# A change to a kernel

A Trainium2 kernel in raw Bass. Each change is traced through the code before it is run; then its result is given, and at the end why.

## The inputs

From the reference program:

~~~python
D_MODEL = 1024
BATCH = 1
SEQ = 256
DEPTH = 2
MEM_LEN = 256
EPS = 1e-6
N_EVEN = (DEPTH + 1) // 2
N_ODD = DEPTH // 2
MLSTM_HEADS = 4
MLSTM_DQK = 64
MLSTM_DV = 128
MLSTM_CHUNK = 64
GATE_SOFTCAP = 15.0
SB_HEADS = 4
SB_DH = 128
SB_BLOCK = 128
GDN_HEADS = 8
GDN_DK = 128
GDN_DV = 128
GDN_CONV = 4
GDN_CHUNK = 64
XA_HEADS = 4
XA_DH = D_MODEL // XA_HEADS
D_FF = 4 * D_MODEL
ML_QK = MLSTM_HEADS * MLSTM_DQK
ML_V = MLSTM_HEADS * MLSTM_DV
SB_W = SB_HEADS * SB_DH
AB_SIZES = (ML_QK, ML_QK, ML_V, ML_V, MLSTM_HEADS, MLSTM_HEADS, SB_W, SB_W, SB_W)
AB_IN = sum(AB_SIZES)
AB_OUT = ML_V + SB_W
GDN_QK = GDN_HEADS * GDN_DK
GDN_VW = GDN_HEADS * GDN_DV
GDN_CONV_CH = 2 * GDN_QK + GDN_VW
C_SIZES = (GDN_CONV_CH, GDN_VW, GDN_HEADS, GDN_HEADS)
C_IN = sum(C_SIZES)
HEAD_DIM = 64
ROPE_DIM = HEAD_DIM // 4
ROPE_THETA = 500000.0
N_FOX_HEADS = 8
N_DSA_HEADS = 8
N_MOBA_HEADS = D_MODEL // HEAD_DIM
DSA_KV_RANK = 128
DSA_NOPE_DIM = HEAD_DIM - ROPE_DIM
DSA_V_DIM = HEAD_DIM
def setup_inputs(seed=0):
    out = dict(first_inputs(seed))
    for name, value in second_inputs(seed + 1).items():
        if name != "x":
            out[name + "_2"] = value
    return out
def setup_inputs(seed=0):
    import zlib
    import numpy as np
    out = dict(_drawn_inputs(seed))
    spreads = {}
    factors = {'ab_b_i': 8.0,
     'ab_head_gain': 5.139,
     'c_head_gain': 6.787,
     'xa_norm': 8.0,
     'mem_norm': 8.0,
     'attn_norm_2': 5.035,
     'ffn_norm_2': 4.976,
     'final_norm_2': 2.839,
     'g_ckv_2': 8.0,
     'conv_b_2': 8.0}
    for name, (base, spread) in spreads.items():
        noise = np.random.default_rng([zlib.crc32(name.encode()), seed]).standard_normal(out[name].shape)
        drawn = base * np.exp(spread * noise) if base else spread * noise
        out[name] = jnp.asarray(drawn.astype(out[name].dtype))
    for name, factor in factors.items():
        out[name] = (out[name] * factor).astype(out[name].dtype)
    return out
~~~

## The kernel

This version passes the check below. Parts that the changes do not touch are left out, as marked.

~~~python
from contextlib import ExitStack
import numpy as np
import concourse.bass as bass
from concourse import mybir
F32 = mybir.dt.float32
F32R = mybir.dt.float32r
I32 = mybir.dt.int32
ACT = mybir.ActivationFunctionType
ALU = mybir.AluOpType
AX = mybir.AxisListType.X
P = 128
T = 256
TT = T // P
D = 1024
C = D // P
EPS = 1e-6
BIG = 1e30
# ... lines 18 to 22 left out
BANKS = 4
ML_H, SB_H, GD_H, XA_H, FOX_H, DSA_H, IDX_H, MOBA_H = 4, 4, 8, 4, 8, 8, 4, 16
# ... lines 25 to 50 left out
CONSTS = {}
def _const_columns():
    at = 0
    for name, n in (("inv_freq", 1), ("eps", 1), ("zero", 1), ("ones", T), ("ident", P),
# ... lines 55 to 57 left out
        CONSTS[name] = (at, n)
        at += n
    return at
N_CONST = _const_columns()
SMALLS = {}
def _small_columns():
    at = 0
    for name, n in (("mix_norm", 2 * C), ("xa_norm", 2 * C), ("mem_norm", C), ("mlp_norm", 2 * C), ("final_norm", C),
# ... lines 66 to 72 stand in the diff
N_SMALL = _small_columns()
class Counts:
    def __init__(self, eng, sems):
        self.eng, self.sems, self.seen = eng, sems, {}
    def expect(self, name, n=1):
        self.seen[name] = self.seen.get(name, 0) + n
        return self.seen[name]
    def more(self, name, n=1):
        self.eng.wait_ge(self.sems(name), self.expect(name, n))
def build_program(nc, panels, consts_in, smalls_in, x_in, mem_in, pos_in, out):
    with ExitStack() as ctx:
        def sb(name, shape, dt=F32):
            return ctx.enter_context(nc.sbuf_tensor(name, shape, dt))
        sems = {}
        def sem(name):
            if name not in sems:
                sems[name] = ctx.enter_context(nc.semaphore(name))
            return sems[name]
# ... lines 91 to 103 left out
        scratch, mix_hi = sb_over("scratch", "mix_hi", [P, C, T], F32, F32R)
        mixT, mix_lo = sb_over("mixT", "mix_lo", [P, C, T], F32, F32R)
        WORK = 17208
        work, work_r = sb_over("work", "work_parts", [P, WORK], F32, F32R)
# ... lines 108 to 111 left out
        ps_act = ctx.enter_context(nc.psum_tensor("ps_act", [P, BANKS, 2 * T], F32))
        ps_dve = ctx.enter_context(nc.psum_tensor("ps_dve", [P, BANKS, 2 * T], F32))
        panel_here = [sem(f"panel_here{i}") for i in range(RING)]
        def const(name, rows=P):
            at, n = CONSTS[name]
            return consts[0:rows, at:at + n]
        def small(name, rows=P):
            at, n = SMALLS[name]
            return smalls[0:rows, at:at + n]
# ... lines 121 to 123 left out
        def area(at, *shape, of=None):
            n = int(np.prod(shape))
            assert at + n <= WORK, (at, shape)
            v = (of or work)[:, at:at + n]
            if len(shape) == 2:
                return v.rearrange("p (a b) -> p a b", b=shape[1])
            if len(shape) == 3:
                return v.rearrange("p (a b c) -> p a b c", b=shape[1], c=shape[2])
# ... lines 132 to 137 stand in the diff
        scores_sb = [area(SM + 512 * i, 2, T) for i in range(3)]
        probs_sb = [area(SM + 1536 + 512 * i, 2, T) for i in range(3)]
        probs_t = [area(SM + 3072 + 512 * i, 512) for i in range(2)]
        negmax = [area(SM + 4096 + 8 * i, 8) for i in range(3)]
# ... lines 142 to 162 left out
        gd_row = lambda i: mixT[0:GD_H, (4 + i) % C, :]
        qk_sq = [area(13312 + 512 * i, 2, T) for i in range(2)]
        conv_y = [sq[:, 2 * i:2 * i + 2, :] for i in range(4)]
        gd_gb = [scratch[:, 2 * i:2 * i + 2, :] for i in range(2)]
        gd_dec = [scratch[:, 4 + i, :].rearrange("p (c s) -> p c s", c=2) for i in range(2)]
        gd_eg = [scratch[:, 6, i * P:(i + 1) * P] for i in range(2)]
# ... lines 169 to 179 stand in the diff
        idx_r = [area(12032 + 512 * i, 2, T) for i in range(2)]
# ... lines 181 to 188 stand in the diff
        ff_gu = [area(11264 + 512 * i, 2, T) for i in range(4)]
        ff_y = [area(13312 + 256 * i, T) for i in range(4)]
        ff_s = [area(14336 + 256 * i, T) for i in range(4)]
        sel = const("sel", 8).rearrange("p (h c) -> p h c", h=8)
# ... lines 193 to 196 left out
        def _(sp):
# ... lines 198 to 210 left out
                    sp.wait_ge(sem("panels_used"), r * RING + (s + 1 - RING))
                    sp.dma_start(ring[:, s, :], panels[r * RING + s]).then_inc(panel_here[s], 16)
            for n in range(rounds * RING, N_PANELS):
                sp.wait_ge(sem("panels_used"), n + 1 - RING)
# ... lines 215 to 219 left out
        def _(pool):
            def low_part(s, n):
                pool.wait_ge(sem("hi_made"), n + 1)
                pool.tensor_tensor(ring_lo[:, s, :], ring[:, s, :], plain(ring_hi[:, s, :]),
                                   ALU.subtract).then_inc(sem("lo_made"), 1)
# ... lines 225 to 231 left out
        def _(pe):
            told = Counts(pe, sem)
            state = {"head": 0, "block": 0, "used": 0, "act": 0, "dve": 0}
            owner = {"act": [], "dve": []}
            def bank(who, freed_by):
                n = state[who]
                state[who] += 1
                if n >= BANKS:
                    name, value = owner[who][n - BANKS]
                    pe.wait_ge(sem(name), value)
                owner[who].append((freed_by, told.expect(freed_by)))
                return (ps_act if who == "act" else ps_dve)[:, n % BANKS, :]
            def mm(o, lhsT, rhs, start, stop, full=None):
                ins = pe.matmul(o, lhsT, rhs, start=start, stop=stop, skip_group_check=True)
                mark(ins, full)
# ... lines 247 to 250 left out
                    ins.then_inc(sem("panels_used"), 1)
                    state["used"] -= 1
            def flip(o, a, full=None):
                mark(pe.transpose(o, a, ident[0:a.shape[0], 0:a.shape[0]]), full)
# ... lines 255 to 265 left out
            def project(who, freed_by, src, k_chunks, m_tiles, need=None, skip=(), then=None, after=None):
                for m0 in range(0, m_tiles, 2):
                    o = bank(who, freed_by)
                    for m in range(m0, m0 + 2):
                        for k in range(k_chunks):
                            if need and m == 0:
                                need(k)
                            s, cols, ends = weights()
                            if m in skip:
                                state["used"] += ends
                                continue
                            last = k == k_chunks - 1 and (m == m0 + 1 or m + 1 in skip)
                            product(o[:, (m - m0) * T:(m - m0 + 1) * T], (ring_hi[:, s, cols], ring_lo[:, s, cols]),
                                    (src[0][:, k, :], src[1][:, k, :]), k == 0, k == k_chunks - 1,
                                    who if last else None, ends)
                    if then and m0 == 0:
                        then()
                    if after:
                        after(m0 // 2)
# ... lines 285 to 311 left out
            def pairs_of(name):
                def need(k):
                    if k % 2 == 0:
# ... lines 315 to 321 stand in the diff
                        scores(s, bank("dve", "smax"))
                    if 2 <= s < heads + 2:
                        h = s - 2
# ... lines 325 to 350 stand in the diff
                project_tokens("act", "mem_values", x_parts, 2)
                norm_sums(added=4)
                project_tokens("act", "mem_values", x_parts, 2)
                project("act", "act_out", x_parts, C, 8, need=pairs_of("normed"))
                pe.wait_ge(sem("act_out"), told.seen["act_out"])
                def scores(h, o):
                    for t in range(TT):
                        for c in range(2):
# ... lines 359 to 367 stand in the diff
                        then=lambda: norm_sums(added=4))
                project("dve", "resid", (h_hi, h_lo), FF // P, C, need=pairs_of("hidden"))
            def ffn():
                project("dve", "gate_up", x_parts, C, 2 * FF2_C, need=pairs_of("stream_parts"),
                        then=lambda: norm_sums(added=4))
                project("dve", "resid", (f_hi, f_lo), FF2_C, C, need=lambda k: told.more("ff_hidden"))
            def rotate(raw, at, made="act_out"):
                pe.wait_ge(sem(made), at)
# ... lines 376 to 378 left out
            def gates_ab():
                o = bank("dve", "gate_sums")
                w_if = small("w_if").rearrange("p (k c) -> p k c", k=C)
# ... lines 382 to 424 left out
            pe.wait_ge(sem("act_out"), sb_at)
# ... lines 426 to 437 left out
            pe.wait_ge(sem("act_out"), told.seen["act_out"])
# ... lines 439 to 455 left out
            project("dve", "resid", mix_parts, C, 8,
                    need=lambda k: told.more("mix_parts", 3 if k == 0 else 1) if k in (0, 2) else None)
# ... lines 458 to 482 left out
            for half in range(2):
# ... lines 484 to 530 left out
                pe.wait_ge(sem("t_ready"), told.seen["t_ready"])
                at = {}
# ... lines 533 to 537 left out
                for hh in range(HALF):
                    pe.wait_ge(sem("act_out"), at[hh])
# ... lines 540 to 542 left out
                for hh in range(HALF):
                    pe.wait_ge(sem("act_out"), at[hh])
# ... lines 545 to 548 left out
                for hh in range(HALF):
                    h = half * HALF + hh
                    pe.wait_ge(sem("act_out"), at[hh])
# ... lines 552 to 555 left out
                for g in range(2):
                    pe.wait_ge(sem("osq"), told.seen["osq"] - 2 + 2 * g)
# ... lines 558 to 565 left out
            def gates_even():
                o = bank("dve", "gate_sums")
                w_fi = small("w_fi").rearrange("p (k c) -> p k c", k=C)
# ... lines 569 to 580 left out
            pe.wait_ge(sem("act_out"), ckv_at)
            mm(bank("act", "rstd")[:, 0:T], ones, sq[:, 0, :], True, True, "act")
            project("act", "act_out", x_parts, C, 4)
            dq_at = told.seen["act_out"]
            pe.wait_ge(sem("roped"), told.seen["roped"])
            for t in range(TT):
                for i in range(2):
                    o = bank("act", "idx_relu")
                    r = slice(64 * i, 64 * i + 64)
                    for g in range(2):
# ... lines 591 to 642 stand in the diff
            for n in range(8):
                rotate((mo_q if n < 4 else mo_k)[:, 2 * (n % 4):2 * (n % 4) + 2, :], n + 1, "moba_qk")
# ... lines 645 to 659 stand in the diff
        def _(act):
            told = Counts(act, sem)
            state = {"n": 0, "norm": 0, "split": 0}
            said, last = {}, []
            def tell(ins, name):
                said[name] = said.get(name, 0) + 1
                ins.then_inc(sem(name), 1)
                last[:] = [name]
            def settle():
                if last:
                    act.wait_ge(sem(last[0]), said[last[0]])
            def step(ins):
                tell(ins, "act_step")
                settle()
# ... lines 674 to 679 left out
            def take():
                n = state["n"]
                state["n"] += 1
                settle()
                act.wait_ge(sem("act_full"), n + 1)
                return ps_act[:, n % BANKS, :]
            def copy_out(dst, scale=1.0, name="act_out", cols=2 * T, func=ACT.Copy):
                src = take()[:, 0:cols]
                if len(dst.shape) == 3:
                    src = src.rearrange("p (a b) -> p a b", b=dst.shape[2])
                tell(act.activation(dst, src, func, scale=scale), name)
# ... lines 691 to 698 left out
            def rsqrt(cols, mean):
                log_exp()
                o = take()
                r = rstd[:, state["norm"] % 2, 0:cols]
                state["norm"] += 1
                m = meansq[:, (state["norm"] - 1) % 2, 0:cols]
# ... lines 705 to 727 stand in the diff
                step(act.activation(dst, dst, ACT.Exp, scale=-1.0))
                return act.activation(dst, dst, ACT.Ln, bias=1.0)
            def memory_keys(l, start, stop):
                for p in range(start, stop):
                    reach(f"xk{l}", 2 * p + 1)
                    copy_out(xk[:, 2 * p:2 * p + 2, :], name="mem_keys")
            def xa(l):
                for p in range(4):
                    reach(f"xv{l}", 2 * p + 1)
                    if p == 2:
                        rsqrt(T, 1.0 / D)
                    copy_out(xv[:, :, p * T:(p + 1) * T], name="mem_values")
                for p in range(4):
# ... lines 741 to 747 stand in the diff
                rsqrt(T, 1.0 / D)
                for m in range(0, FF // P, 2):
                    reach(f"w1_{l}", m + 1)
                    told.more("relu")
                    settle()
                    step(act.activation(hT[:, m:m + 2, :], hT[:, m:m + 2, :], ACT.Square))
                    tell(act.activation(h_hi[:, m:m + 2, :], hT[:, m:m + 2, :], ACT.Copy), "hidden_hi")
# ... lines 755 to 775 left out
            for p, (dst, scale) in enumerate(drains):
# ... lines 777 to 789 left out
            drains = [(ml_q, {}), (ml_k, {"scale": 64 ** -0.5})]
            drains += [(ml_v[:, :, p * T:(p + 1) * T], {}) for p in range(2)]
            drains += [(ml_gate[:, 2 * p:2 * p + 2, :], {}) for p in range(2)]
            for s in range(SB_H + 2):
# ... lines 794 to 806 left out
                if s <= SB_H:
                    reach("ab_in", 15 + 2 * s)
                    copy_out(drains[s + 1][0], **drains[s + 1][1])
# ... lines 810 to 813 left out
            for h in range(ML_H):
                told.more("ml_d")
                for j in range(2):
                    ins = act.activation(ml_w[h % 2][:, j, :], ml_d[h % 2][:, j, :], ACT.Exp,
                                         bias=ab_cols[:, 4 * j + h:4 * j + h + 1])
# ... lines 819 to 872 left out
            for half in range(2):
                for s in range(HALF + 1):
                    if s < HALF:
                        h = half * HALF + s
                        told.more("gb")
                        for c in range(2):
                            act.activation(gd_dec[h % 2][:, c, :], gd_dec[h % 2][:, c, :], ACT.Exp,
                                           bias=gd_cols[:, 4 + c, h:h + 1])
                        act.activation(gd_eg[h % 2], gd_gb[h % 2][:, 0, P:T], ACT.Exp)
                        settle()
                        tell(act.activation(gd_kc[h % 2], gd_cols[:, 0, h:h + 1], ACT.Exp, scale=-1.0,
                                       bias=gd_gb[h % 2][:, 0, P - 1:P]), "decays")
# ... lines 885 to 938 left out
            tell(act.activation(ev[:, EV_CKV, :], o[:, 0:T], ACT.Copy), "act_out")
            rsqrt(T, 1.0 / P)
            for p in range(2):
                reach("even_in", 2 * p + 7)
                copy_out(ev[:, EV_DQ + 2 * p:EV_DQ + 2 * p + 2, :], scale=0.125)
            reach("even_in", 10)
            for i in range(4):
# ... lines 946 to 952 stand in the diff
            for p in range(2):
                reach("even_in", 2 * p + 15)
# ... lines 955 to 969 stand in the diff
            rsqrt(T, 1.0 / D)
            told.more("norm_columns", TT)
            for p in range(4):
# ... lines 973 to 982 stand in the diff
        @block.vector
        def _(dve):
            told = Counts(dve, sem)
            state = {"n": 0, "norm": 0}
            said, last = {}, []
            def tell(ins, name):
                said[name] = said.get(name, 0) + 1
                ins.then_inc(sem(name), 1)
                last[:] = [name]
            def settle():
                if last:
                    dve.wait_ge(sem(last[0]), said[last[0]])
            def step(ins):
                tell(ins, "dve_step")
                settle()
            def take():
                n = state["n"]
                state["n"] += 1
                settle()
                dve.wait_ge(sem("dve_full"), n + 1)
                return ps_dve[:, n % BANKS, :]
# ... lines 1004 to 1012 left out
            def spread(ap, n):
                return ap.rearrange("p (a b) -> p a b", a=1).broadcast_to((ap.shape[0], n, ap.shape[1]))
# ... lines 1015 to 1049 left out
                    tell(dve.tensor_tensor(xT[:, c:c + 2, :], xT[:, c:c + 2, :], o, ALU.add), "resid")
# ... lines 1051 to 1062 left out
            def mix_parts(drained):
                for c in range(0, C, 2):
                    if drained[c // 2]:
                        told.more("mix_out", drained[c // 2])
                    in_parts(mix_hi, mix_lo, mixT, slice(c, c + 2), "mix_parts")
            def mix_half(p0):
                for c in (2 * p0, 2 * p0 + 2):
                    in_parts(mix_hi, mix_lo, mixT, slice(c, c + 2), "mix_parts")
# ... lines 1071 to 1084 stand in the diff
                    if s:
                        h = s - 1
# ... lines 1087 to 1094 stand in the diff
                o = pair(take())
                dve.tensor_tensor(rope_tmp, o, spread(sinT[:, :], 2), ALU.mult)
                step(dve.tensor_tensor(raw, raw, spread(cosT[:, :], 2), ALU.mult))
                tell(dve.tensor_tensor(raw, raw, rope_tmp, ALU.add), "roped")
            def causal_mask(name):
                return pair(const(name))
            xa_gain, mlp_gain, ffn_gain = small("xa_norm"), small("mlp_norm"), small("ffn_norm_2")
# ... lines 1102 to 1108 stand in the diff
                f = spread(factors(T), 2)
                for m in range(0, FF // P + 2, 2):
                    if m < FF // P:
                        o = pair(take())
                        tell(dve.scalar_tensor_tensor(hT[:, m:m + 2, :], o, 0.0, f, ALU.max, ALU.mult), "relu")
                    if m:
                        cs = slice(m - 2, m)
# ... lines 1116 to 1119 left out
            def ffn(l, gain, add):
                f = spread(factors(T), 2)
                w = small("conv_w_2").rearrange("p (l m j) -> p l m j", l=2, j=3)[:, l]
                bias = small("conv_b_2")[:, l * FF2_C:(l + 1) * FF2_C]
# ... lines 1124 to 1190 left out
            tell(dve.tensor_copy(ab_cols[:, 0:8], take()[:, 0:8]), "cols")
# ... lines 1192 to 1272 left out
            tell(dve.tensor_scalar(gd_cols[:, 4:6, :], gd_cols[:, 0:2, :], -1.0, None, ALU.mult), "cols")
# ... lines 1274 to 1334 left out
            renorm(xT, small("final_norm"), "renewed")
            norm(small("attn_norm_2")[:, 0:C])
            r = lambda i: ev_rows[0:FOX_H, i, :]
            o = take()
            dve.tensor_copy(iw, o[:, T:T + 8].rearrange("p (a b) -> p a b", b=4))
            tell(dve.tensor_scalar(r(1), o[0:FOX_H, 0:T], small("b_fox_f_2", FOX_H), None, ALU.add), "gate_sums")
# ... lines 1341 to 1347 stand in the diff
            tell(dve.scalar_tensor_tensor(ckv_n, ev[:, EV_CKV, :], small("g_ckv_2"), f, ALU.mult, ALU.mult), "ckv")
            causal = causal_mask("causal")
            for i in range(4):
# ... lines 1351 to 1362 left out
            step(dve.scalar_tensor_tensor(idx_acc, idx_acc, 0.0625, causal, ALU.mult, ALU.add))
            for _ in range(TOPK // 8):
                for t in range(TT):
                    ins = dve.max(top8[:, t, :], idx_acc[:, t, :])
                step(ins)
                for t in range(TT):
                    ins = dve.match_replace(idx_acc[:, t, :], top8[:, t, :], idx_acc[:, t, :], -3e38)
# ... lines 1370 to 1380 stand in the diff
            for t in range(TT):
                ins = dve.tensor_tensor_reduce(mo_diag, f[:, t * P:(t + 1) * P], ident, 1.0, 0.0, ALU.mult,
                                               ALU.add, mo_norm[:, t:t + 1])
                tell(ins, "norm_columns")
                settle()
            for n in range(8):
                raw = (mo_q if n < 4 else mo_k)[:, 2 * (n % 4):2 * (n % 4) + 2, :]
                tell(dve.scalar_tensor_tensor(raw, pair(take()), 0.125 if n < 4 else 1.0, spread(f, 2), ALU.mult,
# ... lines 1389 to 1396 stand in the diff
def blocks_of(w):
    k, m = w.shape
    return w.reshape(k // P, P, m // P, P).transpose(2, 0, 1, 3).reshape(-1, P, P)
def columns(a):
    a = np.asarray(a)
    return a.reshape(-1, P).T
def feature_major(a):
    return np.ascontiguousarray(a.T.reshape(C, P, T).transpose(1, 0, 2))
def weight_stream(i):
    wi, e = i["ab_w_in"][0], i["w_in_even_2"][0]
    at = np.cumsum([0, 256, 256, 512, 512, 4, 4, 512, 512, 512])
    mq, mk, mv, mo, _, _, sq_, sk, sv = (wi[:, at[n]:at[n + 1]] for n in range(9))
    at = np.cumsum([0, 512, 512, 512, 8, 512, 128, 16, 256, 64, 4])
    fq, fk, fv, _, dq, ckv, kr, iq, ik, _ = (e[:, at[n]:at[n + 1]] for n in range(10))
# ... lines 1411 to 1424 left out
    parts = []
# ... lines 1426 to 1431 left out
def small_operands(i):
    s = np.zeros((P, N_SMALL), i["x"].dtype)
    def put(name, a):
        at, n = SMALLS[name]
        a = a.reshape(a.shape[0], -1)
        assert a.shape[1] == n, (name, a.shape)
        s[0:a.shape[0], at:at + n] = a
    for name in ("mix_norm", "xa_norm", "mem_norm", "mlp_norm", "final_norm", "attn_norm_2", "ffn_norm_2",
                 "final_norm_2", "ab_head_gain", "c_head_gain", "g_ckv_2", "conv_b_2"):
        put(name, columns(i[name]))
    put("c_conv_w", i["c_conv_w"][0].reshape(4, 24, P).transpose(2, 1, 0))
    put("conv_w_2", i["conv_w_2"].reshape(2, 3, FF2_C, P).transpose(3, 0, 2, 1))
    for name in ("ab_b_i", "ab_b_f", "c_a_log", "c_dt_bias", "b_fox_f_2"):
        put(name, i[name][0][:, None])
    w, e = i["ab_w_in"][0], i["w_in_even_2"][0]
    narrow = {"w_if": w[:, 1536:1544], "w_ba": i["c_w_in"][0][:, 4096:4112],
# ... lines 1448 to 1456 stand in the diff
    c = np.zeros((P, N_CONST), np.float32)
    def put(name, a):
        at, n = CONSTS[name]
        c[0:a.shape[0], at:at + n] = a.reshape(a.shape[0], n)
    i = np.arange(P)
    t = np.arange(T)
    put("ident", np.eye(P))
# ... lines 1464 to 1475 left out
    put("strict_t", np.where(first < other, 0.0, -BIG))
    put("strict01_t", np.where(first < other, 1.0, 0.0))
    levels = np.zeros((P, LEVELS, P))
    for k in range(LEVELS):
        s, q = i[:, None] >> k, i[None, :] >> k
        levels[:, k, :] = (s % 2 == 0) & (q == s + 1)
    put("levels_t", levels)
# ... lines 1483 to 1489 stand in the diff
        freq[base:base + 8, 0] = inv
    put("inv_freq", freq)
    put("eps", np.full((P, 1), EPS))
# ... lines 1493 to 1510 left out
~~~

## The check

Each version is built for the chip and then run in the instruction-level simulator with its race detector on. The run must end, and the outputs must be finite and agree with the reference within bounds. A version can fail by a data race, a semaphore race, a deadlock, NaN or inf, wrong values, a read of memory that it has not written, or a refusal by the build. The simulator fills memory that was never written with NaN and refuses most reads of bytes that still belong to an earlier tile.

## Change 1, to the kernel above

~~~diff
--- before.py
+++ after.py
@@ -66,7 +66,7 @@
                     ("attn_norm_2", 2 * C), ("ffn_norm_2", 2 * C), ("final_norm_2", C), ("ab_head_gain", ML_H),
                     ("c_head_gain", 1), ("c_conv_w", 24 * 4), ("conv_w_2", 2 * FF2_C * 3), ("conv_b_2", 2 * FF2_C),
                     ("g_ckv_2", 1), ("ab_b_i", 1), ("ab_b_f", 1), ("c_a_log", 1), ("c_dt_bias", 1), ("b_fox_f_2", 1),
-                    ("w_if", C * 8), ("w_ba", C * 16), ("w_fi", C * 12), ("w_uk_2", 4 * P), ("w_uv_2", DSA_H * 64)):
+                    ("w_if", C * 8), ("w_ba", C * 16), ("w_fi", C * 12), ("w_uk_2", DSA_H * 64), ("w_uv_2", DSA_H * 64)):
         SMALLS[name] = (at, n)
         at += n
     return at
@@ -132,6 +132,8 @@
             return v
         def pair(ap):
             return ap.rearrange("p (a b) -> p a b", b=T)
+        def spread_rows(ap):
+            return ap.rearrange("p (a b) -> p a b", a=1).broadcast_to((ap.shape[0], 2, ap.shape[1]))
         def plain(ap):
             return ap.bitcast(F32)
         SM = WORK - 8 * 512 - 48
@@ -169,11 +171,11 @@
         gd_kc = [scratch[:, 7, i:i + 1] for i in range(2)]
         ev = area(0, 17, T)
         EV_IQ, EV_IK, EV_KR, EV_CKV, EV_DQ, EV_FQ, EV_FK = 0, 2, 3, 4, 5, 9, 13
-        fv = area(4352, 2, 512)
-        qlat = area(5376, 8, T)
-        olat = area(7424, 8, T)
+        fv, dv = (area(4352 + 1040 * i, 2 * 8, 65) for i in range(2))
+        dk = area(6432, 4, T)
+        sel_r = area(7456, 8 * P, of=work_r)
+        rows_r = area(8480, T, of=work_r)
         ckv_n = area(9472, T)
-        ckv_tok = area(9728, 2, P)
         ev_rows = area(9984, 4, T)
         dsa_mask = area(11008, 2, T)
         idx_acc = area(11520, 2, T)
@@ -181,8 +183,15 @@
         iw = area(13056, 2, 4)
         top8 = area(13064, 2, 8)
         rope_tmp = sq[:, 2:4, :]
-        mo_q, mo_k, mo_v = area(0, 8, T), area(2048, 8, T), area(4096, 2, D)
-        mo_diag, mo_norm = area(6144, P), area(6144 + P, TT)
+        mo_q, mo_k, mo_v = area(0, 8, T), area(2048, 8, T), area(4096, 2 * 16, 65)
+        mo_diag, mo_norm = area(6176, P), area(6176 + P, TT)
+        AT = WORK - 3 * 1024 - 2 * 768 - 2 * T - 48
+        pair_scores = [area(AT + 1024 * i, 4, T) for i in range(3)]
+        pair_pt = [area(AT + 3072 + 768 * i, 2, 384) for i in range(2)]
+        pair_out = [area(AT + 4608 + T * i, T) for i in range(2)]
+        pair_max = [area(AT + 5120 + 8 * i, 8) for i in range(3)]
+        pair_rcp = [area(AT + 5144 + 8 * i, 8) for i in range(2)]
+        head_cols = {}
         xq, xk, xv = area(0, 8, T), area(2048, 8, T), area(4096, TT, D)
         h_hi, h_lo, hT = area(0, 32, T, of=work_r), area(8192, 32, T, of=work_r), area(8192, 32, T)
         f_hi, f_lo, ffT = area(0, FF2_C, T, of=work_r), area(5632, FF2_C, T, of=work_r), area(5632, FF2_C, T)
@@ -315,7 +324,7 @@
                         told.more(name)
                 return need
             x_parts, mix_parts = (x_hi, x_lo), (mix_hi, mix_lo)
-            def softmax_heads(heads, scores, values, causal=True, drained="mix_out"):
+            def softmax_heads(heads, scores, values):
                 at = {}
                 for s in range(heads + 3):
                     if s < heads:
@@ -325,26 +334,66 @@
                         o = bank("act", "act_out")
                         at[h] = told.seen["act_out"]
                         told.more("pnorm")
-                        blocks = [(0, 0, 0), (0, 1, P), (1, 1, T)] if causal else \
-                            [(k, t, k * T + t * P) for k in range(2) for t in range(2)]
+                        blocks = [(k, t, k * T + t * P) for k in range(2) for t in range(2)]
                         for n, (k, t, to) in enumerate(blocks):
                             flip(o[:, to:to + P], probs_sb[h % 3][:, t, k * P:(k + 1) * P],
                                  "act" if n == len(blocks) - 1 else None)
                     if s >= 3:
                         h = s - 3
                         pe.wait_ge(sem("act_out"), at[h])
-                        o = bank("act", drained)
+                        o = bank("act", "mix_out")
                         parts = values(h)
                         p = probs_t[h % 2]
-                        for n, (rows, to, v) in enumerate(parts):
+                        for n, (to, v) in enumerate(parts):
                             last = "act" if n == len(parts) - 1 else None
-                            mm(o[rows, to:to + T], v(0), p[:, 0:T], True, False)
-                            if causal:
-                                mm(o[rows, to + P:to + T], v(1), p[:, T:T + P], False, True, last)
-                            else:
-                                mm(o[rows, to:to + T], v(1), p[:, T:2 * T], False, True, last)
+                            mm(o[:, to:to + T], v(0), p[:, 0:T], True, False)
+                            mm(o[:, to:to + T], v(1), p[:, T:2 * T], False, True, last)
             def out_project():
                 project("dve", "resid", mix_parts, C, 8, need=pairs_of("mix_parts"))
+            def attend(name, pairs, keys, values, bias=None):
+                at = {}
+                feats = told.seen.get("mix_lo", 0)
+                for s in range(pairs + 4):
+                    if s < pairs:
+                        o = [bank("dve", "smax") for _ in range(2)]
+                        if bias:
+                            for i in range(2):
+                                bias(2 * s + i, o[i])
+                        for t in range(TT):
+                            n = (t + 1) * P
+                            for i in range(2):
+                                q, k = keys(s, slice(64 * i, 64 * i + 64))
+                                mm(o[i][:, t * T:t * T + n], q[:, t * P:(t + 1) * P], k[:, 0:n], not bias, True,
+                                   "dve" if t else None)
+                    if 2 <= s < pairs + 2:
+                        told.more("pair_exp")
+                        for i in range(2):
+                            o = bank("act", "act_out")
+                            for n, (k, t) in enumerate(((0, 0), (0, 1), (1, 1))):
+                                flip(o[:, n * P:(n + 1) * P], pair_scores[(s - 2) % 3][:, 2 * i + t, k * P:(k + 1) * P],
+                                     "act" if n == 2 else None)
+                        at[s - 2] = told.seen["act_out"]
+                    if 3 <= s < pairs + 3:
+                        p = s - 3
+                        pe.wait_ge(sem("act_out"), at[p])
+                        o = bank("dve", "head_scaled")
+                        for i in range(2):
+                            v, pt = values(2 * p + i), pair_pt[p % 2][:, i, :]
+                            a = o[:, i * 65:i * 65 + 65]
+                            mm(a, pt[:, 0:P], v[0], True, True)
+                            a = o[:, (2 + i) * 65:(2 + i) * 65 + 65]
+                            mm(a, pt[:, P:T], v[0], True, False)
+                            mm(a, pt[:, T:T + P], v[1], False, True, "dve" if i else None)
+                    if s >= 4:
+                        p = s - 4
+                        pe.wait_ge(sem("head_scaled"), told.seen["head_scaled"] - min(1, pairs + 3 - s))
+                        head_cols[name, p] = state["act"] % BANKS
+                        o = bank("act", "mix_lo")
+                        for t in range(TT):
+                            flip(o[:, t * P:(t + 1) * P], pair_out[p % 2][:, t * P:(t + 1) * P], "act" if t else None)
+                return feats
+            def out_project_chunks(feats):
+                project("dve", "resid", mix_parts, C, 8, need=lambda k: pe.wait_ge(sem("mix_lo"), feats + k + 1))
             def memory_keys(after=None):
                 project("act", "mem_keys", x_parts, C, 8, need=pairs_of("mem_parts"), after=after)
             def xa():
@@ -359,9 +408,9 @@
                             mm(o[:, t * T:(t + 1) * T], xq[:, 2 * h + c, t * P:(t + 1) * P], xk[:, 2 * h + c, :],
                                c == 0, c == 1, "dve" if t and c else None)
                 def values(h):
-                    return [(slice(0, P), c * T, lambda k, c=c: xv[:, k, h * T + c * P:h * T + (c + 1) * P])
+                    return [(c * T, lambda k, c=c: xv[:, k, h * T + c * P:h * T + (c + 1) * P])
                             for c in range(2)]
-                softmax_heads(XA_H, scores, values, causal=False)
+                softmax_heads(XA_H, scores, values)
                 out_project()
             def mlp():
                 project("dve", "relu", x_parts, C, FF // P, need=pairs_of("stream_parts"),
@@ -591,52 +640,33 @@
                         mm(o[:, g * T:(g + 1) * T], ev[r, EV_IQ + g, t * P:(t + 1) * P], ev[r, EV_IK, :], True,
                            True, "act" if g else None)
             told.more("ckv")
-            o = bank("act", "act_out")
-            for t in range(TT):
-                flip(o[:, t * P:(t + 1) * P], ckv_n[:, t * P:(t + 1) * P], "act" if t else None)
+            w_uk, w_uv = small("w_uk_2"), small("w_uv_2")
+            for g0 in range(0, 4, 2):
+                o = bank("dve", "dsa_keys")
+                for j in range(2):
+                    mm(o[:, j * T:(j + 1) * T], w_uk[:, (g0 + j) * P:(g0 + j + 1) * P], ckv_n, True, True,
+                       "dve" if j else None)
+            for k in range(2):
+                mm(bank("act", "act_out"), ckv_n[:, k * P:(k + 1) * P], w_uv, True, True, "act")
             project("act", "act_out", x_parts, C, 8)
             project_tokens("act", "act_out", x_parts, 2)
             rotate(ev[:, EV_DQ:EV_DQ + 2, :], dq_at)
             rotate(ev[:, EV_DQ + 2:EV_DQ + 4, :], dq_at)
             pe.wait_ge(sem("act_out"), told.seen["act_out"])
             told.more("gate_rows")
-            def half_rows(h):
-                return slice(64 * (h % 2), 64 * (h % 2) + 64)
-            def fox_scores(h, o):
-                r = half_rows(h)
-                for t in range(TT):
-                    n = (t + 1) * P
-                    mm(o[:, t * T:t * T + n], ev[r, EV_FQ + h // 2, t * P:(t + 1) * P],
-                       ev[r, EV_FK + h // 2, 0:n], True, False)
-                    mm(o[:, t * T:t * T + n], sel[0:FOX_H, h, :], ev_rows[0:FOX_H, 0, 0:n], False, True,
-                       "dve" if t else None)
-            softmax_heads(FOX_H, fox_scores, lambda h: [(half_rows(h), 0, lambda k: fv[:, k, h * 64:(h + 1) * 64])])
+            def fox_bias(h, o):
+                mm(o, sel_r[:, h * P:(h + 1) * P], spread_rows(rows_r), True, False)
+            told.more("values_ones", 2)
+            told.more("sel_ready")
+            feats = attend("fox", FOX_H // 2,
+                           lambda p, r: (ev[r, EV_FQ + p, :], ev[r, EV_FK + p, :]),
+                           lambda h: [fv[:, k * 8 + h, :] for k in range(2)], bias=fox_bias)
             pe.wait_ge(sem("roped"), told.seen["roped"])
-            w_uk = small("w_uk_2").rearrange("p (g c) -> p g c", c=P)
-            w_uv = small("w_uv_2").rearrange("p (g c) -> p g c", c=64)
-            for i in range(2):
-                for g0 in range(0, 4, 2):
-                    o = bank("act", "act_out")
-                    r = half_rows(i)
-                    for j in range(2):
-                        mm(o[:, j * T:(j + 1) * T], w_uk[r, g0 + j, :], ev[r, EV_DQ + g0 + j, :], True, True,
-                           "act" if j else None)
-            pe.wait_ge(sem("act_out"), told.seen["act_out"])
-            def dsa_scores(h, o):
-                r = half_rows(h)
-                for t in range(TT):
-                    n = (t + 1) * P
-                    mm(o[:, t * T:t * T + n], qlat[:, h, t * P:(t + 1) * P], ckv_n[:, 0:n], True, False)
-                    mm(o[:, t * T:t * T + n], ev[r, EV_DQ + h // 2, t * P:(t + 1) * P], ev[r, EV_KR, 0:n],
-                       False, True, "dve" if t else None)
-            softmax_heads(DSA_H, dsa_scores, lambda h: [(slice(0, P), 0, lambda k: ckv_tok[:, k, :])], drained="act_out")
-            pe.wait_ge(sem("act_out"), told.seen["act_out"])
-            for g in range(4):
-                o = bank("act", "mix_out")
-                for i in range(2):
-                    mm(o[half_rows(i), 0:T], w_uv[:, 2 * g + i, :], olat[:, 2 * g + i, :], True, True,
-                       "act" if i else None)
-            out_project()
+            pe.wait_ge(sem("dsa_keys"), told.seen["dsa_keys"])
+            attend("dsa", DSA_H // 2,
+                   lambda p, r: (ev[r, EV_DQ + p, :], dk[r, p, :]),
+                   lambda h: [dv[:, k * 8 + h, :] for k in range(2)])
+            out_project_chunks(feats)
             ffn()
             project("dve", "moba_qk", x_parts, C, 16, need=pairs_of("stream_parts"),
                     then=lambda: norm_sums(added=4))
@@ -645,15 +675,11 @@
                 if n % 2:
                     project_tokens("act", "act_out", x_parts, 1)
             pe.wait_ge(sem("roped"), told.seen["roped"])
-            def moba_scores(h, o):
-                r = half_rows(h)
-                for t in range(TT):
-                    n = (t + 1) * P
-                    mm(o[:, t * T:t * T + n], mo_q[r, h // 2, t * P:(t + 1) * P], mo_k[r, h // 2, 0:n], True, True,
-                       "dve" if t else None)
-            softmax_heads(MOBA_H, moba_scores,
-                          lambda h: [(half_rows(h), 0, lambda k: mo_v[:, k, h * 64:(h + 1) * 64])])
-            out_project()
+            pe.wait_ge(sem("act_out"), told.seen["act_out"])
+            told.more("values_ones")
+            feats = attend("moba", MOBA_H // 2, lambda p, r: (mo_q[r, p, :], mo_k[r, p, :]),
+                           lambda h: [mo_v[:, k * 16 + h, :] for k in range(2)])
+            out_project_chunks(feats)
             ffn()
             norm_sums(added=3)
         @block.scalar
@@ -705,23 +731,35 @@
                 step(act.activation(m, o[:, 0:cols], ACT.Identity, bias=eps, scale=mean))
                 step(act.activation(r, m, ACT.Ln))
                 tell(act.activation(r, r, ACT.Exp, scale=-0.5), "rstd")
-            def softmax_heads(heads, causal, drain):
-                pt_cols = T + P if causal else 2 * T
+            def softmax_heads(heads, drain):
                 for s in range(heads + 3):
                     if s < heads:
                         told.more("smax")
                         for t in range(2):
-                            n = (t + 1) * P if causal else T
-                            ins = act.activation(probs_sb[s % 3][:, t, 0:n], scores_sb[s % 3][:, t, 0:n], ACT.Exp,
+                            ins = act.activation(probs_sb[s % 3][:, t, :], scores_sb[s % 3][:, t, :], ACT.Exp,
                                                  bias=negmax[s % 3][:, t:t + 1], accum_out=rowsum[s % 3][:, t:t + 1])
                         tell(ins, "sexp")
                     if 2 <= s < heads + 2:
-                        copy_out(probs_t[(s - 2) % 2][:, 0:pt_cols], cols=pt_cols)
+                        copy_out(probs_t[(s - 2) % 2], cols=2 * T)
                     if s >= 3:
                         drain(s - 3)
-            def head_out(h):
-                r = slice(64 * (h % 2), 64 * (h % 2) + 64)
-                tell(act.activation(mixT[r, h // 2, :], take()[r, 0:T], ACT.Copy), "mix_out")
+            def attend(pairs, chunk):
+                for s in range(pairs + 4):
+                    if s < pairs:
+                        told.more("pair_max")
+                        b = pair_scores[s % 3]
+                        for n in range(4):
+                            cols = P if n % 2 == 0 else T
+                            ins = act.activation(b[:, n, 0:cols], b[:, n, 0:cols], ACT.Exp,
+                                                 bias=pair_max[s % 3][:, 4 + n:5 + n])
+                        tell(ins, "pair_exp")
+                    if 2 <= s < pairs + 2:
+                        for i in range(2):
+                            copy_out(pair_pt[(s - 2) % 2][:, i, :], cols=T + P)
+                    if s >= 4:
+                        tell(act.activation(mix_hi[:, chunk + s - 4, :], take()[:, 0:T], ACT.Copy), "mix_hi")
+            def values_out(dst):
+                tell(act.activation(dst, take().rearrange("p (t h d) -> p t h d", t=2, d=64), ACT.Copy), "act_out")
             def logs(dst, src):
                 log_exp()
                 step(act.activation(dst, src, ACT.Abs))
@@ -741,7 +779,7 @@
                     reach(f"xq{l}", 2 * p + 1)
                     copy_out(xq[:, 2 * p:2 * p + 2, :], scale=(D // XA_H) ** -0.5)
                 reach(f"xo{l}")
-                softmax_heads(XA_H, False, lambda h: copy_out(mixT[:, 2 * h:2 * h + 2, :], name="mix_out"))
+                softmax_heads(XA_H, lambda h: copy_out(mixT[:, 2 * h:2 * h + 2, :], name="mix_out"))
                 squares(f"xo{l}", C, 4)
             def mlp(l):
                 reach(f"w1_{l}", 1)
@@ -946,7 +984,8 @@
                 if i >= 2:
                     told.more("idx_used")
                 copy_out(idx_r[i % 2], name="idx_relu", func=ACT.Relu)
-            copy_out(ckv_tok, cols=T)
+            for k in range(2):
+                copy_out(dv[:, 8 * k:8 * k + 8, 0:64])
             for p in range(2):
                 reach("even_in", 2 * p + 11)
                 copy_out(ev[:, EV_FQ + 2 * p:EV_FQ + 2 * p + 2, :], scale=0.125)
@@ -955,15 +994,11 @@
                 copy_out(ev[:, EV_FK + 2 * p:EV_FK + 2 * p + 2, :])
             for p in range(2):
                 reach("even_in", 2 * p + 19)
-                copy_out(fv[:, :, p * T:(p + 1) * T])
+                values_out(fv[:, :, 0:64].rearrange("p (t h) d -> p t h d", t=2)[:, :, 4 * p:4 * p + 4, :])
+            tell(act.activation(sel_r, const("sel"), ACT.Copy), "sel_ready")
             reach("even_out")
-            softmax_heads(FOX_H, True, head_out)
-            for i in range(2):
-                for g0 in range(0, 4, 2):
-                    copy_out(qlat[:, 2 * g0 + i:2 * g0 + i + 3:2, :])
-            softmax_heads(DSA_H, True, lambda h: copy_out(olat[:, h, :], cols=T))
-            for g in range(4):
-                copy_out(mixT[:, 4 + g, :], cols=T, name="mix_out")
+            attend(FOX_H // 2, 0)
+            attend(DSA_H // 2, 4)
             squares("even_out", C, 4)
             ffn(0)
             reach("odd_in", 1)
@@ -973,10 +1008,12 @@
                 reach("odd_in", 2 * p + 17)
                 o = pair(take())
                 for t in range(TT):
-                    ins = act.activation(mo_v[:, t, p * T:(p + 1) * T], o[:, t, :], ACT.Copy, scale=mo_norm[:, t:t + 1])
+                    ins = act.activation(mo_v[:, 16 * t + 4 * p:16 * t + 4 * p + 4, 0:64],
+                                         o[:, t, :].rearrange("p (h d) -> p h d", d=64), ACT.Copy,
+                                         scale=mo_norm[:, t:t + 1])
                 tell(ins, "act_out")
             reach("odd_out")
-            softmax_heads(MOBA_H, True, head_out)
+            attend(MOBA_H // 2, 0)
             squares("odd_out", C, 4)
             ffn(1)
             rsqrt(T, 1.0 / D)
@@ -1071,14 +1108,41 @@
             def mem_parts():
                 for c in range(0, C, 2):
                     in_parts(x_hi, x_lo, memn, slice(c, c + 2), "mem_parts")
-            def softmax_heads(heads, mask, causal=True):
+            def attend(name, pairs, mask, chunk):
+                for s in range(pairs + 5):
+                    if s < pairs:
+                        b, m = pair_scores[s % 3], pair_max[s % 3]
+                        for i in range(2):
+                            o = take()
+                            for t in range(2):
+                                n = (t + 1) * P
+                                ins = dve.tensor_tensor_reduce(b[:, 2 * i + t, 0:n], o[:, t * T:t * T + n],
+                                                               mask[:, t, 0:n], 1.0, -BIG, ALU.add, ALU.max,
+                                                               m[:, 2 * i + t:2 * i + t + 1])
+                            tell(ins, "smax")
+                        settle()
+                        tell(dve.tensor_scalar(m[:, 4:8], m[:, 0:4], -1.0, None, ALU.mult), "pair_max")
+                    if s >= 5:
+                        p = s - 5
+                        told.more("mix_hi")
+                        o = ps_act[:, head_cols[name, p], 0:T]
+                        tell(dve.tensor_tensor(mix_lo[:, chunk + p, :], o, plain(mix_hi[:, chunk + p, :]), ALU.subtract),
+                             "mix_lo")
+                    if 3 <= s < pairs + 3:
+                        p = s - 3
+                        o = take()[:, 0:260].rearrange("p (a b) -> p a b", b=65)
+                        f = pair_rcp[p % 2]
+                        step(dve.reciprocal(f[:, 0:4].rearrange("p (a b) -> p a b", b=1), o[:, :, 64:65]))
+                        tell(dve.tensor_tensor(pair_out[p % 2].rearrange("p (a b) -> p a b", b=64), o[:, :, 0:64],
+                                               f[:, 0:4].rearrange("p (a b) -> p a b", b=1).broadcast_to((P, 4, 64)),
+                                               ALU.mult), "head_scaled")
+            def softmax_heads(heads, mask):
                 for s in range(heads + 1):
                     if s < heads:
                         o = take()
                         b = scores_sb[s % 3]
                         for t in range(2):
-                            n = (t + 1) * P if causal else T
-                            ins = dve.tensor_tensor_reduce(b[:, t, 0:n], o[:, t * T:t * T + n], mask[:, t, 0:n], 1.0, -BIG,
+                            ins = dve.tensor_tensor_reduce(b[:, t, :], o[:, t * T:(t + 1) * T], mask[:, t, :], 1.0, -BIG,
                                                            ALU.add, ALU.max, rowsum_max[s % 3][:, t:t + 1])
                         step(ins)
                         tell(dve.tensor_scalar(negmax[s % 3][:, 0:2], rowsum_max[s % 3][:, 0:2], -1.0, None, ALU.mult), "smax")
@@ -1087,8 +1151,7 @@
                         told.more("sexp")
                         step(dve.reciprocal(rowsum[h % 3][:, 2:4], rowsum[h % 3][:, 0:2]))
                         for t in range(2):
-                            n = (t + 1) * P if causal else T
-                            ins = dve.tensor_scalar(probs_sb[h % 3][:, t, 0:n], probs_sb[h % 3][:, t, 0:n],
+                            ins = dve.tensor_scalar(probs_sb[h % 3][:, t, :], probs_sb[h % 3][:, t, :],
                                                     rowsum[h % 3][:, 2 + t:3 + t], None, ALU.mult)
                         tell(ins, "pnorm")
             def rope(raw):
@@ -1102,7 +1165,7 @@
             zero = const("zero")
             def xa(l):
                 norm(xa_gain[:, l * C:(l + 1) * C], ("mem_values", 4))
-                softmax_heads(XA_H, pair(zero.broadcast_to((P, TT * T))), causal=False)
+                softmax_heads(XA_H, pair(zero.broadcast_to((P, TT * T))))
                 mix_parts([1, 1, 1, 1])
                 residual(mlp_gain[:, l * C:(l + 1) * C], add=4)
             def mlp(l):
@@ -1341,7 +1404,12 @@
             told.more("gate_logs")
             step(log_sigmoid(r(1), r(2)))
             step(dve.tensor_tensor_scan(r(3), one, r(2), 0.0, ALU.mult, ALU.add))
-            tell(dve.tensor_scalar(r(0), r(3), -1.0, None, ALU.mult), "gate_rows")
+            step(dve.tensor_scalar(r(0), r(3), -1.0, None, ALU.mult))
+            step(dve.memset(plain(rows_r), 0.0))
+            step(dve.tensor_copy(rows_r[0:8, :], r(0)))
+            tell(dve.tensor_tensor(rows_r[32:40, :], r(0), plain(rows_r[0:8, :]), ALU.subtract), "gate_rows")
+            for v in (fv, dv):
+                tell(dve.memset(v[:, :, 64:65], 1.0), "values_ones")
             rope(ev[:, 0:2, :])
             rope(ev[:, 2:4, :])
             f = factors(T)
@@ -1370,11 +1438,13 @@
                 step(ins)
             step(dve.tensor_scalar(dsa_mask, idx_acc, -2e38, -BIG, ALU.is_gt, ALU.mult))
             step(dve.tensor_tensor(dsa_mask, dsa_mask, causal, ALU.add))
+            for g in range(2):
+                tell(dve.tensor_tensor(dk[:, 2 * g:2 * g + 2, :], pair(take()), spread(ev[:, EV_KR, :], 2), ALU.add),
+                     "dsa_keys")
             rope(ev[:, EV_DQ:EV_DQ + 2, :])
             rope(ev[:, EV_DQ + 2:EV_DQ + 4, :])
-            softmax_heads(FOX_H, causal)
-            softmax_heads(DSA_H, dsa_mask)
-            mix_parts([4, 4, 2, 2])
+            attend("fox", FOX_H // 2, causal, 0)
+            attend("dsa", DSA_H // 2, dsa_mask, 4)
             residual(ffn_gain[:, 0:C], add=4)
             ffn(0, small("attn_norm_2")[:, C:2 * C], 4)
             f = factors(T)
@@ -1389,8 +1459,8 @@
                                               ALU.mult), "moba_qk")
             for n in range(8):
                 rope((mo_q if n < 4 else mo_k)[:, 2 * (n % 4):2 * (n % 4) + 2, :])
-            softmax_heads(MOBA_H, causal)
-            mix_parts([4, 4, 4, 4])
+            tell(dve.memset(mo_v[:, :, 64:65], 1.0), "values_ones")
+            attend("moba", MOBA_H // 2, causal, 0)
             residual(ffn_gain[:, C:2 * C], add=4)
             ffn(1, None, 3)
             renorm(xT, small("final_norm_2"), "renewed")
@@ -1448,9 +1518,9 @@
               "w_fi": np.concatenate([e[:, 1536:1544], e[:, 2520:2524]], axis=1)}
     for name, a in narrow.items():
         put(name, a.reshape(C, P, -1).transpose(1, 0, 2))
-    uk = np.zeros((2, 64, 4, P), s.dtype)
-    uk[:, 16:] = i["w_uk_2"][0].reshape(P, 4, 2, 48).transpose(2, 3, 1, 0)
-    put("w_uk_2", uk.reshape(P, 4 * P))
+    uk = np.zeros((P, DSA_H, 64), s.dtype)
+    uk[:, :, 16:] = i["w_uk_2"][0]
+    put("w_uk_2", uk)
     put("w_uv_2", i["w_uv_2"][0])
     return s
 def constants():
@@ -1483,7 +1553,7 @@
     sel = np.zeros((8, 8, P))
     for h in range(8):
         sel[h, h] = 1.0
-    put("sel", sel)
+    put("sel", np.concatenate([sel, np.zeros((24, 8, P)), sel]))
     freq = np.zeros((P, 1), np.float32)
     inv = np.float32(500000.0) ** (-np.arange(0, 16, 2, dtype=np.float32) / np.float32(16))
     for base in (0, 8, 64, 72):
~~~

### Trace

1. The diff in order.
- `w_uk_2` is declared with `DSA_H * 64` = 512 columns, still 512. `spread_rows` is a broadcast view.
- `fv`/`dv` become 65 wide; `dk`, `sel_r`, `rows_r`, widened `mo_v` and the `pair_*` buffers at `AT` are new.
- PE: `softmax_heads` loses its causal form. `attend` and `out_project_chunks` are new (semaphores `pair_exp`, `head_scaled`, `mix_lo`). DSA gains explicit keys and values. Fox bias becomes a matmul over `sel_r`/`rows_r`.
- ACT: `attend`, `values_out`, strided value copies, `sel_ready`.
- DVE: `attend`, `rows_r`, `values_ones`, `dsa_keys`.
- Host: `uk` layout, and `sel` repeated at rows 32..39.

2. Space. `fv` is 4352..5392, `dv` 5392..6432, `dk` 6432..7456, `sel_r` 7456..8480, `rows_r` 8480..8736, below `ckv_n` at 9472. `mo_v` is 4096..6176 and `mo_diag` 6176..6304. `AT` = 17208-3072-1536-512-48 = 12040. Scores end at 15112, `pair_pt` at 16648, `pair_out` at 17160, `pair_max` at 17184, `pair_rcp` at 17200, under 17208. `pair_scores[0]` overlaps `idx_r`, `iw` and `top8`, whose last printed uses precede DVE's `attend`. No live overlap is visible.

3. Do bank orders agree? Per step PE takes DVE banks as two `smax`, then one `head_scaled` for 3<=s<pairs+3; DVE takes two, then one over the same range. On the ACT side PE issues two flip banks, then one `mix_lo` bank at s>=4; ACT drains two `copy_out`, then one `mix_hi`. Before fox, PE's two `dsa_keys` banks and two rotates match DVE's two `dsa_keys` takes and two ropes. The orders agree.

4. Can the rings deadlock? At a middle PE step s, the first DVE bank reuses the values bank of step s-2, freed in DVE step s-2. The first ACT bank reuses the mix bank of step s-2 (pair s-6), freed by `mix_lo` in DVE step s-1. That DVE step needs PE banks only through s-1 and `mix_hi` from ACT step s-2. The dependence always points to earlier steps, so no cycle forms.

5. The wait `told.seen["head_scaled"] - min(1, pairs + 3 - s)`, pairs = 4. At s=4 the values banks of pairs 0 and 1 are counted, 2-1 = 1: pair 0. At s=6 it is 4-1 = 3: pair 2. At s=7 no bank was added, 4-0 = 4: pair 3. Each wait names the right pair.

6. Buffer reuse. `pair_scores[s%3]` is flipped at PE step s+2 and rewritten by DVE at s+3 after a `take()` whose matmuls follow those flips. Matmuls complete in program order, as the Trainium skill states on TensorE, so the take covers the flips. `pair_pt` is read at PE step p+3 and rewritten at ACT step p+4 behind later flips. `pair_out` is flipped at p+4 and rewritten at DVE step p+5 after a values bank of PE step p+5. `pair_max` is protected by PE's `pair_exp` wait two steps later. All are ordered.

7. Do ACT and DVE collide on the mix bank? `head_cols[name, p] = state["act"] % BANKS` is recorded just before `bank` uses that same n. ACT copies it and tells `mix_hi`; DVE executes `told.more("mix_hi")` before reading; PE reuses the bank only after `mix_lo`. Under the Trainium skill's PSUM rule even two reads in one bank and quadrant collide, but the semaphore separates these.

8. Accumulation flags. Fox bias writes all 512 columns with start=True, and both score matmuls use `not bias` = False, so they add. Without bias, the t=1 start clears bits of the bank, which, per the Trainium skill's PSUM page, leaves data untouched; t=0 is already final. For values, 65-column groups run one after another: slot 2 starts and is accumulated before slot 1 starts. No open group is interrupted. The two row halves `64*i` target different banks.

9. Layout. Values go to slot 2*t+i, so `pair_out` column is t*128+i*64+d; its flip puts head 2p+i on rows 64i..64i+63 of the chunk. Flips (0,0),(0,1),(1,1) match `pt[:,0:P]`, `[P:T]`, `[T:T+P]`. Score row 2*i+t with bias `4+n` agrees, and n even uses 128 columns. No unwritten upper block is read.

10. Normalisation. Column 64 is set to 1 for `fv`, `dv`, then `mo_v`; PE waits `values_ones` 2, then 3. The 65th result is the row sum, and the reciprocal is stepped before the multiply. ACT writes only columns 0:64, so the memsets share no bytes with the copies. PE waits for all `act_out` before each value use.

11. Fox bias. `rows_r` is zeroed, rows 0:8 get the rounded value, rows 32:40 the residual, each behind `step`; both SBUF inputs start at partition 0, so they share a quadrant. `sel_r` has ones at rows h and 32+h, zeros elsewhere, so high and low parts sum. PE waits `gate_rows` and `sel_ready`. The matmul gives `o` as [128,512] and the moving operand as [128,2,256]: equal counts, 512 columns, one bank. How the builder compares those shapes, or treats zeros written through the fp32 view of an fp32r operand, is not printed.

12. DSA algebra. `uk[:, :, 16:]` leaves each head's first 16 columns zero; `w_uk` chunk g holds heads 2g and 2g+1, and adding `EV_KR` supplies the rotary rows. This equals the two former score products. `dv` is the value projection moved ahead of the weighting, which is linear. The assignment needs `w_uk_2[0]` shaped (128,8,48); the old reshape is consistent with that, but the input's declaration is not printed.

13. Aliases and counts. ACT now writes `mix_hi` over `scratch`. Its first such write follows PE's flip, which follows `head_scaled`, which follows DVE's earlier scratch work in queue order. Both ends drop `mix_out` and `mix_parts` together for these blocks. `out_project_chunks` waits `feats + k + 1`: fox and dsa give eight increments, moba eight. DVE's `mix_lo` follows `mix_hi`, so both operands are covered.

14. Forecast. No certain fault was found. The riskiest access is DVE's read of an ACT bank through `head_cols`, closed by `told.more("mix_hi")` and by `bank("act", "mix_lo")`. Remaining doubt lies with builder acceptance of the broadcast fp32r operand and the unprinted input shape. A pass is expected.

Verdict before the run: it passes the check (chance of passing: 80 in 100).

### Result

The version passed the check. It also gave the right result on a Trainium2 chip.

## Why change 1 passed

A near version failed with a data race:

~~~text
PsumBankConflict: PSUM bank conflict (core 0): PE WRITE(ps_dve) and the earlier PE WRITE(ps_dve) both use PSUM bank 4, partitions 0-31, and nothing orders them: the earlier instruction is PE instruction #7537 and engine PE is only synchronized with PE instructions through #7533. PSUM collision: two Tensor Engine matmuls from different row tiles (stationary operands at SBUF partitions 0 and 64, tiling mode 64x128) write the same PSUM bank quadrant (partitions 0-127 and 0-127) without ordering. The PE array runs different row tiles of one tiling mode concurrently; on trn2 this is NRT error 1004 (PSUM_COLLISION) at 4 or more fp32 columns per matmul and silently wrong sums at 1-2 columns.
[cut]
~~~

From that version to this one:

~~~diff
--- before.py
+++ after.py
@@ -367,5 +367,5 @@
                                    "dve" if t else None)
                     if 2 <= s < pairs + 2:
-                        told.more("sexp")
+                        told.more("pair_exp")
                         for i in range(2):
                             o = bank("act", "act_out")
@@ -656,5 +656,5 @@
             told.more("gate_rows")
             def fox_bias(h, o):
-                mm(o, sel_r[0:40, h * P:(h + 1) * P], spread_rows(rows_r[0:40, :]), True, False)
+                mm(o, sel_r[:, h * P:(h + 1) * P], spread_rows(rows_r), True, False)
             told.more("values_ones", 2)
             told.more("sel_ready")
@@ -753,5 +753,5 @@
                             ins = act.activation(b[:, n, 0:cols], b[:, n, 0:cols], ACT.Exp,
                                                  bias=pair_max[s % 3][:, 4 + n:5 + n])
-                        tell(ins, "sexp")
+                        tell(ins, "pair_exp")
                     if 2 <= s < pairs + 2:
                         for i in range(2):
@@ -996,5 +996,5 @@
                 reach("even_in", 2 * p + 19)
                 values_out(fv[:, :, 0:64].rearrange("p (t h) d -> p t h d", t=2)[:, :, 4 * p:4 * p + 4, :])
-            tell(act.activation(sel_r[0:40, :], const("sel", 40), ACT.Copy), "sel_ready")
+            tell(act.activation(sel_r, const("sel"), ACT.Copy), "sel_ready")
             reach("even_out")
             attend(FOX_H // 2, 0)
@@ -1406,5 +1406,5 @@
             step(dve.tensor_tensor_scan(r(3), one, r(2), 0.0, ALU.mult, ALU.add))
             step(dve.tensor_scalar(r(0), r(3), -1.0, None, ALU.mult))
-            step(dve.memset(plain(rows_r[0:40, :]), 0.0))
+            step(dve.memset(plain(rows_r), 0.0))
             step(dve.tensor_copy(rows_r[0:8, :], r(0)))
             tell(dve.tensor_tensor(rows_r[32:40, :], r(0), plain(rows_r[0:8, :]), ALU.subtract), "gate_rows")
~~~

The easiest place to break was the fox score bank. `bias(2 * s + i, o[i])`, which is `fox_bias` here, opens it with a matmul, and the scores from `slice(64 * i, 64 * i + 64)` then accumulate into it. For i = 1 those scores stand at partitions 64 to 127. No wait separates the two matmuls.

The line that keeps it right is `mm(o, sel_r[:, h * P:(h + 1) * P], spread_rows(rows_r), True, False)`. It contracts over all 128 partitions, so the bias is not a row tile in the scores' mode.

In the near version `sel_r[0:40, ...]` and `rows_r[0:40, :]` made a short operand at partition 0. The message reports stationary operands at partitions 0 and 64, mode 64x128, both writing one bank quadrant. That fits bias against the i = 1 scores; the exact pair is likely, since the message gives only an instruction number. The rule, that different row tiles of one tiling mode may not write one bank quadrant unordered, stands in the message and in the Trainium skill's PSUM page.

The added rows are harmless: `memset(plain(rows_r), 0.0)` and the zeros of `constants()` fill them. The old `sel[0:FOX_H, h, :]` had 8 rows, so likely another mode protected it.

The near version's shared `sexp` is a separate difference, not what the message reports.

The trace in hindsight. The forecast was right, but the deciding risk was not closed. Step 8 says "The two row halves `64*i` target different banks", which is true of the scores. It never compares the bias's row tile with the scores' in the same bank. Step 11 checks contents and counts of `sel_r`, not the contraction height that decides the case. Step 14's riskiest access was ordered, but it is not where the near version failed.

Recounted, one detail is false. Step 2 says that `pair_scores[0]` overlaps `top8`, but `pair_scores[0]` is 12040..13064 and `top8` starts at 13064, so `top8` lies under `pair_scores[1]`. The ordering that step 2 gives covers that overlap as well. Step 3 rested partly on the left-out body of `rotate`. The run settles step 11's doubt over the broadcast fp32r operand and step 12's over the shape of `w_uk_2`; the version passed the check with both, and the chip gave the right result.

To carry over. When matmuls of different contraction heights accumulate into one PSUM bank, work out each one's row tile and tiling mode from its partitions. Two different row tiles of one mode that write one bank quadrant need ordering, while here the full 128 rows removed the conflict.
